# A change to a kernel

A Trainium2 kernel in Tile. Each change is traced through the code before it is run; then its result is given, and at the end why.

## The inputs

From the reference program:

~~~python
D_MODEL = 1024
BATCH = 1
SEQ = 2048
DEPTH = 1
MIX_WIDTH = D_MODEL
SB_WIDTH = D_MODEL // 2
SB_HEADS = 8
SB_HEAD_DIM = SB_WIDTH // SB_HEADS
POOL_WIDTH = MIX_WIDTH - SB_WIDTH
POOL_WINDOWS = (2, 4, 8, 16)
POOL_GROUPS = len(POOL_WINDOWS)
POOL_GROUP_DIM = POOL_WIDTH // POOL_GROUPS
IN_WIDTH = 3 * SB_WIDTH + POOL_WIDTH
D_FF = -(-8 * D_MODEL // (3 * 256)) * 256
Q_BLOCK = 128
N_MOD = 6
EPS = 1e-6
kernel_name = "hybrid_stickbreak_pool_block"
_drawn_inputs = setup_inputs
def setup_inputs(seed: int = 0) -> dict:
    key = jax.random.key(seed)
    ks = jax.random.split(key, 16)
    f32 = jnp.float32
    def nrm(k, shape, fan_in):
        return jax.random.normal(k, shape, f32) * fan_in ** -0.5
    def gain(k):
        return 1.0 + 0.05 * jax.random.normal(k, (DEPTH, D_MODEL), f32)
    return {
        "x": jax.random.normal(ks[0], (BATCH, SEQ, D_MODEL), f32),
        "c": jax.random.normal(ks[1], (BATCH, D_MODEL), f32),
        "w_cond": nrm(ks[2], (DEPTH, D_MODEL, N_MOD * D_MODEL), D_MODEL),
        "b_cond": 0.01 * jax.random.normal(ks[3], (DEPTH, N_MOD * D_MODEL), f32),
        "g_mix_pre": gain(ks[4]),
        "g_mix_post": gain(ks[5]),
        "w_in": nrm(ks[6], (DEPTH, D_MODEL, IN_WIDTH), D_MODEL),
        "w_pool": nrm(ks[7], (DEPTH, POOL_GROUPS, POOL_GROUP_DIM, POOL_GROUP_DIM), POOL_GROUP_DIM),
        "pool_scale": 1.0 + 0.1 * jax.random.normal(ks[8], (DEPTH, POOL_WIDTH), f32),
        "w_out": nrm(ks[9], (DEPTH, MIX_WIDTH, D_MODEL), MIX_WIDTH),
        "g_ffn_pre": gain(ks[10]),
        "g_ffn_post": gain(ks[11]),
        "w_gate": nrm(ks[12], (DEPTH, D_MODEL, D_FF), D_MODEL),
        "w_up": nrm(ks[13], (DEPTH, D_MODEL, D_FF), D_MODEL),
        "w_down": nrm(ks[14], (DEPTH, D_FF, D_MODEL), D_FF),
    }
def setup_inputs(seed=0):
    import zlib
    import numpy as np
    out = dict(_drawn_inputs(seed))
    spreads = {}
    factors = {'b_cond': 3.724}
    for name, (base, spread) in spreads.items():
        noise = np.random.default_rng([zlib.crc32(name.encode()), seed]).standard_normal(out[name].shape)
        drawn = base * np.exp(spread * noise) if base else spread * noise
        out[name] = __import__('jax').numpy.asarray(drawn.astype(out[name].dtype))
    for name, factor in factors.items():
        out[name] = (out[name] * factor).astype(out[name].dtype)
    return out
~~~

## The kernel

This version passes the check below.

~~~python
from contextlib import ExitStack
import concourse.bass as bass
import concourse.tile as tile
from concourse import mybir
from concourse.masks import make_identity
from concourse._compat import with_exitstack
F32 = mybir.dt.float32
F32R = mybir.dt.float32r
AF = mybir.ActivationFunctionType
ALU = mybir.AluOpType
ET = mybir.EngineType
PSUM = bass.MemoryType.PSUM
DRAM = bass.MemoryType.DRAM
P = 128
S = 2048
D = 1024
KC = D // P
HEADS = 8
DH = 64
SBW = 512
NG = 4
DFF = 2816
NF = DFF // P
TB = 512
NTB = S // TB
NT = S // P
EPS = 1e-6
NEG = -1e30
WT = 4
LAG = 2
OFF = 7
@with_exitstack
def block_kernel(ctx, tc, x, c, w_cond, b_cond, g_mix_pre, g_mix_post, w_in, w_pool,
                 pool_scale, w_out, g_ffn_pre, g_ffn_post, w_gate, w_up, w_down, out):
    nc = tc.nc
    CS, WS, WOS = nc.gpsimd, nc.gpsimd, 4
    xf = x[0]
    of = out[0]
    w_cond, w_in, w_out = w_cond[0], w_in[0], w_out[0]
    w_gate, w_up, w_down = w_gate[0], w_up[0], w_down[0]
    w_pool = w_pool[0]
    def raw(ap):
        return ap.bitcast(F32)
    def split(hi, lo, src, low=nc.vector):
        nc.scalar.copy(hi, src)
        low.tensor_tensor(lo, src, raw(hi), ALU.subtract)
    def rows(w):
        return w.rearrange("(kc p) n -> p kc n", p=P)
    def mm3(ps, terms, first=True, last=True):
        n = len(terms)
        for i, ((lh, ll), (rh, rl)) in enumerate(terms):
            nc.tensor.matmul(ps, lh, rh, start=first and i == 0, stop=False)
            nc.tensor.matmul(ps, lh, rl, start=False, stop=False)
            nc.tensor.matmul(ps, ll, rh, start=False, stop=last and i == n - 1)
    def open_pool(stack, name, bufs=1, side=None):
        kw = {"side": side} if side else {}
        return stack.enter_context(tc.tile_pool(name=name, bufs=bufs, reuse_waits="tile", **kw))
    dram = ctx.enter_context(tc.tile_pool(name="dram", bufs=1, space=DRAM))
    const = ctx.enter_context(tc.tile_pool(name="const", bufs=1))
    def dt(name, shape):
        return dram.tile(shape, F32, tag=name, name=name)
    qd = [[dt(f"qd{i}_{tb}", [2, P, TB]) for tb in range(NTB)] for i in range(4)]
    kd = [[dt(f"kd{i}_{tb}", [2, P, TB]) for tb in range(NTB)] for i in range(4)]
    vd = [dt(f"vd{i}", [TB, HEADS, P]) for i in range(NTB)]
    mtd = [dt(f"mtd{i}", [KC, P, TB]) for i in range(NTB)]
    x1d = [dt(f"x1d{i}", [P, D]) for i in range(NT)]
    h2d = [dt(f"h2d{i}", [P, KC, P]) for i in range(NT // 2)]
    f0d = [dt(f"f0d{i}", [P, TB]) for i in range(NT // 2)]
    gmd = dt("gmd", [P, D])
    gfd = dt("gfd", [P, D])
    ident = const.tile([P, P], F32, tag="ident", name="ident")
    make_identity(nc, ident)
    mhalf = const.tile([P, 1], F32, tag="mhalf", name="mhalf")
    nc.vector.memset(mhalf, -0.5)
    mods = {n: const.tile([P, KC], F32, tag=n, name=n) for n in ("am", "bm", "af", "bf")}
    def rstd_of(pool, ss, name):
        v = pool.tile([P, 1], F32, tag="rs_v", bufs=2, name=f"{name}_v")
        nc.vector.tensor_scalar(v, ss, 1.0 / D, EPS, ALU.mult, ALU.add)
        r = pool.tile([P, 1], F32, tag="rs_r", bufs=2, name=f"{name}_r")
        nc.gpsimd.tensor_tensor(r, v, mhalf, ALU.pow)
        return r
    def modulated_t(pool, new_ps, xs, a, b, name):
        for half in range(2):
            pt = new_ps(f"{name}_pt{half}")
            for j in range(4):
                kc = 4 * half + j
                nc.tensor.transpose(pt[:, j * P:(j + 1) * P], xs[:, kc * P:(kc + 1) * P], ident)
            h32 = pool.tile([P, 4, P], F32, tag="h32", bufs=2, name=f"{name}_h{half}")
            for j in range(4):
                kc = 4 * half + j
                if half:
                    nc.scalar.activation(h32[:, j, :], pt[:, j * P:(j + 1) * P], AF.Identity,
                                         bias=b[:, kc:kc + 1], scale=a[:, kc:kc + 1])
                else:
                    nc.vector.tensor_scalar(h32[:, j, :], pt[:, j * P:(j + 1) * P],
                                            a[:, kc:kc + 1], b[:, kc:kc + 1], ALU.mult, ALU.add)
            yield slice(4 * half, 4 * half + 4), h32
    ph1 = ExitStack()
    order = ExitStack()
    order.enter_context(tc.manual_schedule(engines={ET.PE, ET.Activation, ET.DVE, ET.Pool}))
    psp = ph1.enter_context(tc.tile_pool(name="ps1", bufs=2, space=PSUM, reuse_waits="tile"))
    c1 = open_pool(ph1, "c1")
    wst = open_pool(ph1, "wst", bufs=2)
    up = open_pool(ph1, "up")
    def psum(tag, bufs, name):
        return psp.tile([P, TB], F32, tag=tag, bufs=bufs, name=name)
    mm_ps = lambda name: psum("mm", 2, name)
    z_ps = lambda name: psum("z", 2, name)
    t_ps = lambda name: psum("wt", 2, name)
    av_ps = lambda name: psum("av", 2, name)
    ident_r = c1.tile([P, P], F32R, tag="ident_r", name="ident_r")
    nc.vector.tensor_copy(ident_r, ident)
    ones = c1.tile([P, P], F32, tag="ones", name="ones")
    nc.vector.memset(ones, 1.0)
    neg32 = c1.tile([P, P], F32, tag="neg32", name="neg32")
    nc.gpsimd.memset(neg32, 0.0)
    nc.gpsimd.affine_select(out=neg32, in_=neg32, compare_op=ALU.is_gt, fill=NEG, base=0,
                            pattern=[[-1, P]], channel_multiplier=1)
    neg_r = c1.tile([P, P], F32R, tag="neg_r", name="neg_r")
    nc.vector.tensor_copy(neg_r, neg32)
    rcnt = c1.tile([P, 16], F32, tag="rcnt", name="rcnt")
    for j in range(16):
        nc.gpsimd.memset(rcnt[:, j:j + 1], 1.0 / (j + 1))
    colv = c1.tile([P, 68], F32, tag="colv", name="colv")
    cs = c1.tile([P, KC], F32, tag="cs", name="cs")
    wp = [(c1.tile([P, P], F32R, tag=f"wph{g}", name=f"wph{g}"),
           c1.tile([P, P], F32R, tag=f"wpl{g}", name=f"wpl{g}")) for g in range(NG)]
    halo = [c1.tile([P, 16], F32, tag=f"halo{g}", name=f"halo{g}") for g in range(NG)]
    hts = ExitStack()
    ha = open_pool(hts, "ha", side="right")
    hb = open_pool(hts, "hb", side="right")
    pro = ExitStack()
    hc = open_pool(pro, "hc", side="right")
    tokp = open_pool(pro, "tok", bufs=2, side="right")
    condst = ExitStack()
    cond = open_pool(condst, "cond", bufs=2, side="right")
    ht = {}
    c_sb = cond.tile([P, KC], F32, tag="c", bufs=1, name="c_sb")
    nc.sync.dma_start(c_sb, c[0].rearrange("(p kc) -> p kc", p=P))
    vrows = cond.tile([P, P], F32, tag="vrows", bufs=1, name="vrows")
    nc.sync.dma_start(vrows[0:48, :], b_cond[0].rearrange("(r q) -> r q", q=P))
    nc.sync.dma_start(vrows[48:56, :], g_mix_pre[0].rearrange("(r q) -> r q", q=P))
    nc.sync.dma_start(vrows[56:64, :], g_ffn_pre[0].rearrange("(r q) -> r q", q=P))
    nc.sync.dma_start(vrows[64:68, :], pool_scale[0].rearrange("(r q) -> r q", q=P))
    nc.scalar.activation(cs, c_sb, AF.Sigmoid)
    nc.vector.tensor_tensor(cs, cs, c_sb, ALU.mult)
    tv = t_ps("tv")
    nc.tensor.transpose(tv[:, 0:68], vrows[0:68, :], ident[0:68, 0:68])
    nc.vector.tensor_copy(colv, tv[:, 0:68])
    wc_rows = w_cond.rearrange("(p kc) n -> p kc n", p=P)
    def cond_step(acc, part, kc):
        wc = cond.tile([P, D], F32, tag="wc", bufs=4, name=f"wc{part}_{kc}")
        nc.sync.dma_start(wc, wc_rows[:, kc, part * D:(part + 1) * D])
        if kc == 0:
            nc.vector.tensor_scalar_mul(acc, wc, cs[:, 0:1])
        elif part > 1 and kc % 2:
            nc.scalar.mul(wc, wc, cs[:, kc:kc + 1])
            nc.gpsimd.tensor_tensor(acc, acc, wc, ALU.add)
        else:
            nc.vector.scalar_tensor_tensor(acc, wc, cs[:, kc:kc + 1], acc, ALU.mult, ALU.add)
    def new_acc(part):
        return cond.tile([P, D], F32, tag="acc", bufs=2, name=f"acc{part}")
    def column_part(acc, part, dst):
        ps = t_ps(f"cp{part}")
        for kc in range(KC):
            nc.tensor.matmul(ps[:, kc:kc + 1], acc[:, kc * P:(kc + 1) * P], ones[:, 0:1],
                             start=True, stop=True)
        nc.vector.tensor_tensor(dst, ps[:, 0:KC], colv[:, part * KC:(part + 1) * KC], ALU.add)
    def scale_part(acc, part, dst, g0):
        column_part(acc, part, dst)
        nc.vector.scalar_tensor_tensor(dst, dst, 1.0, colv[:, g0:g0 + KC], ALU.add, ALU.mult)
    def gate_part(acc, part, g_post, dst):
        g = cond.tile([1, D], F32, tag="grow", bufs=1, name=f"gr{part}")
        nc.sync.dma_start(g, g_post)
        b = cond.tile([1, D], F32, tag="brow", bufs=1, name=f"br{part}")
        nc.sync.dma_start(b, b_cond[:, part * D:(part + 1) * D])
        o = cond.tile([P, D], F32, tag="wc", bufs=4, name=f"go{part}")
        for half in range(2):
            cols = slice(half * TB, (half + 1) * TB)
            ps = z_ps(f"gp{part}_{half}")
            nc.tensor.matmul(ps, ones, acc[:, cols], start=True, stop=False)
            nc.tensor.matmul(ps, ones[0:1, :], b[0:1, cols], start=False, stop=True)
            pg = z_ps(f"gg{part}_{half}")
            nc.tensor.matmul(pg, ones[0:1, :], g[0:1, cols], start=True, stop=True)
            nc.scalar.copy(o[:, cols], ps)
            nc.vector.tensor_tensor(o[:, cols], o[:, cols], pg, ALU.mult)
        nc.sync.dma_start(dst, o)
    def rest_of_cond():
        for part in (2, 3, 4, 5):
            acc = new_acc(part)
            for kc in range(KC):
                yield lambda: cond_step(acc, part, kc)
            if part == 2:
                yield lambda: gate_part(acc, part, g_mix_post, gmd)
            elif part == 3:
                yield lambda: column_part(acc, part, mods["bf"])
            elif part == 4:
                yield lambda: scale_part(acc, part, mods["af"], 56)
            else:
                yield lambda: gate_part(acc, part, g_ffn_post, gfd)
    def normed_rows(tb, j, xs=None):
        t0 = tb * TB + j * P
        xt = tokp.tile([P, D], F32, tag="xt", name=f"xt{tb}_{j}")
        nc.sync.dma_start(xt, xf[t0:t0 + P, :])
        if xs is None:
            xs = tokp.tile([P, D], F32, tag="xs", name=f"xs{tb}_{j}")
        ss = tokp.tile([P, 1], F32, tag="ss", name=f"ss{tb}_{j}")
        nc.scalar.activation(xs, xt, AF.Square, accum_out=ss)
        r = rstd_of(tokp, ss, f"x{tb}_{j}")
        nc.vector.tensor_scalar_mul(xs, xt, r)
        return xs
    def new_tokens(tb):
        pool = {0: ha, 1: hc, 2: hb, 3: ha}[tb]
        ht[tb] = (pool.tile([P, KC, TB], F32R, tag="hi", name=f"hth{tb}"),
                  pool.tile([P, KC, TB], F32R, tag="lo", name=f"htl{tb}"))
    def put_tokens(tb, j, xs):
        hi, lo = ht[tb]
        cols = slice(j * P, (j + 1) * P)
        for kcs, h32 in modulated_t(tokp, t_ps, xs, mods["am"], mods["bm"], f"x{tb}_{j}"):
            split(hi[:, kcs, cols], lo[:, kcs, cols], h32, nc.gpsimd if kcs.start == 0 else nc.vector)
            yield
    def token_ops(tb, normed=None):
        new_tokens(tb)
        for j in range(4):
            if normed is None:
                xs = normed_rows(tb, j)
                yield
            else:
                xs = normed[j]
            yield from put_tokens(tb, j, xs)
    def store_qk(tb, ps, dst, name):
        eh = wst.tile([P, TB], F32R, tag="eh", bufs=1, name=f"{name}_{tb}h")
        el = wst.tile([P, TB], F32R, tag="el", bufs=1, name=f"{name}_{tb}l")
        split(eh, el, ps)
        nc.sync.dma_start(dst[tb][0], raw(eh))
        nc.sync.dma_start(dst[tb][1], raw(el))
    def pool_ops(tb, ps, g):
        win = 2 << g
        u = up.tile([P, 16 + TB], F32, tag="u", name=f"u{g}_{tb}")
        def take():
            nc.scalar.copy(u[:, 16:], ps)
            nc.gpsimd.tensor_copy(u[:, 0:16], halo[g])
            nc.gpsimd.tensor_copy(halo[g], u[:, TB:TB + 16])
        yield take
        prev, step, ahead, n = u, 1, 1, 0
        while step < win:
            cur = up.tile([P, 16 + TB], F32, tag=f"us{n % 2}", name=f"us{g}_{tb}_{step}")
            yield lambda: nc.vector.tensor_tensor(cur[:, ahead:], prev[:, ahead:],
                                                  prev[:, ahead - step:16 + TB - step], ALU.add)
            prev, step, ahead, n = cur, 2 * step, ahead + 2 * step, n + 1
        m = up.tile([P, TB], F32, tag="um", name=f"um{g}_{tb}")
        def mean():
            nc.vector.scalar_tensor_tensor(m, prev[:, 16:], 1.0 / win, u[:, 16:], ALU.mult, ALU.subtract)
            if tb == 0:
                first = up.tile([P, 16], F32, tag="uf", name=f"uf{g}")
                nc.vector.tensor_tensor(first[:, 0:win], prev[:, 16:16 + win], rcnt[:, 0:win], ALU.mult)
                nc.vector.tensor_tensor(m[:, 0:win], first[:, 0:win], u[:, 16:16 + win], ALU.subtract)
        yield mean
        mh = up.tile([P, TB], F32R, tag="umh", name=f"umh{g}_{tb}")
        ml = up.tile([P, TB], F32R, tag="uml", name=f"uml{g}_{tb}")
        yield lambda: split(mh, ml, m)
        def finish():
            py = mm_ps(f"y{g}_{tb}")
            mm3(py, [(wp[g], (mh, ml))])
            y = up.tile([P, TB], F32, tag="um", name=f"uy{g}_{tb}")
            nc.vector.tensor_scalar_mul(y, py, colv[:, 64 + g:65 + g])
            nc.sync.dma_start(mtd[tb][4 + g], y)
        yield finish
    small = []
    def run_small():
        if small:
            op = next(small[0], None)
            if op is None:
                small.pop(0)
                run_small()
            else:
                op()
    base = {"q": 0, "k": SBW, "u": 3 * SBW}
    def chunk_load(chunk, th):
        kind, m = chunk
        nm = f"w{kind}{m}_{th}"
        w32 = wst.tile([P, KC, P], F32, tag="w32", name=f"{nm}_32")
        n0 = base[kind] + m * P
        nc.sync.dma_start(w32, rows(w_in)[:, :, n0:n0 + P])
        return (w32, wst.tile([P, KC, P], F32R, tag="wh", name=f"{nm}_h"),
                wst.tile([P, KC, P], F32R, tag="wl", name=f"{nm}_l"))
    def chunk_split(c, part):
        ks = slice(2 * part, 2 * part + 2)
        split(c[1][:, ks, :], c[2][:, ks, :], c[0][:, ks, :], nc.gpsimd)
    def pieces(th, chunks, tasks, loaded):
        loaded = dict(enumerate(loaded))
        for i, (n, tb) in enumerate(tasks):
            kind, m = chunks[n]
            hi, lo = ht[tb]
            nxt = tasks[i + 1][0] if i + 1 < len(tasks) else n
            if nxt != n and nxt not in loaded:
                loaded[nxt] = chunk_load(chunks[nxt], th)
                coming = loaded[nxt]
            else:
                coming = None
            w = loaded[n]
            ps = mm_ps(f"{kind}{m}_{tb}")
            for k in range(KC):
                mm3(ps, [((w[1][:, k, :], w[2][:, k, :]), (hi[:, k, :], lo[:, k, :]))],
                    first=k == 0, last=k == KC - 1)
                if coming and k % 2 == 0:
                    chunk_split(coming, k // 2)
                if k == KC - 1:
                    if kind == "u":
                        small.append(pool_ops(tb, ps, m))
                    else:
                        small.append(iter([lambda a=(tb, ps, (qd if kind == "q" else kd)[m], f"{kind}{m}"): store_qk(*a)]))
                run_small()
                yield
    def v_pieces(wvs, pool):
        for tb in range(NTB):
            hi, lo = ht[tb]
            for j in range(4):
                ps = mm_ps(f"v{tb}_{j}")
                cols = slice(j * P, (j + 1) * P)
                for k in range(KC):
                    mm3(ps, [((hi[:, k, cols], lo[:, k, cols]), (wvs[0][:, k, :], wvs[1][:, k, :]))],
                        first=k == 0, last=k == KC - 1)
                    if k == KC - 1:
                        small.append(iter([lambda a=(tb, j, ps, pool): store_v(*a)]))
                    run_small()
                    yield
    def store_v(tb, j, ps, pool):
        ve = pool.tile([P, HEADS, 2, DH], F32R, tag="ve", name=f"ve{tb}_{j}")
        split(ve[:, :, 0, :], ve[:, :, 1, :], ps.rearrange("p (h d) -> p h d", d=DH))
        nc.sync.dma_start(vd[tb][j * P:(j + 1) * P], raw(ve.rearrange("p h l d -> p h (l d)")))
    def drain_small():
        while small:
            run_small()
    def weave(main, sides):
        for n, _ in enumerate(main):
            for ops, first, every in sides:
                if n >= first and (n - first) % every == 0:
                    next(ops, None)
        for ops, _, _ in sides:
            for _ in ops:
                pass
    def rest_of_cond_ops():
        for op in rest_of_cond():
            op()
            yield
    chunks = [("u", g) for g in range(NG)] + [(kind, hp) for hp in range(4) for kind in "qk"]
    early = [hb.tile([P, 4, D], F32, tag=tag, name=f"early_{tag}") for tag in ("hi", "lo")]
    for g in range(NG):
        nc.gpsimd.memset(halo[g], 0.0)
    new_tokens(0)
    ready = [normed_rows(0, j, early[0][:, j, :]) for j in range(4)]
    loaded = [chunk_load(chunks[0], 0)]
    acc0, acc1 = new_acc(0), new_acc(1)
    for kc in range(KC):
        cond_step(acc0, 0, kc)
        if kc % 2:
            chunk_split(loaded[0], kc // 2)
    column_part(acc0, 0, mods["bm"])
    for kc in range(KC):
        cond_step(acc1, 1, kc)
    scale_part(acc1, 1, mods["am"], 48)
    loaded.append(chunk_load(chunks[1], 0))
    ready1 = []
    for j in range(4):
        for _ in put_tokens(0, j, ready[j]):
            pass
        chunk_split(loaded[1], j)
        ready1.append(normed_rows(1, j, early[1][:, j, :]))
    for g in range(NG):
        w32 = cond.tile([P, P], F32, tag="wp32", name=f"wp32_{g}")
        nc.sync.dma_start(w32, w_pool[g])
        split(wp[g][0], wp[g][1], w32, nc.gpsimd)
    tasks = [(0, 0), (1, 0), (0, 1), (1, 1)] + [(n, tb) for n in range(2, len(chunks)) for tb in range(2)]
    token1 = token_ops(1, ready1)
    next(token1)
    weave(pieces(0, chunks, tasks, loaded),
          [(token1, 0, 2), (rest_of_cond_ops(), 26, 3), (token_ops(2), 100, 6)])
    drain_small()
    condst.close()
    wvp = open_pool(pro, "wv", bufs=2, side="right")
    wvs = (wvp.tile([P, KC, SBW], F32R, tag="wvh", bufs=1, name="wvh"),
           wvp.tile([P, KC, SBW], F32R, tag="wvl", bufs=1, name="wvl"))
    for j in range(4):
        cols = slice(j * P, (j + 1) * P)
        w32 = wst.tile([P, KC, P], F32, tag="w32", name=f"wv32_{j}")
        nc.sync.dma_start(w32, rows(w_in)[:, :, 2 * SBW + j * P:2 * SBW + (j + 1) * P])
        split(wvs[0][:, :, cols], wvs[1][:, :, cols], w32)
    weave(v_pieces(wvs, wvp), [(token_ops(3), 34, 4)])
    drain_small()
    pro.close()
    att = open_pool(ph1, "att", bufs=2)
    kv = {}
    def block_loads(h, tb):
        hp, j = h // 2, h % 2
        r = slice(j * DH, (j + 1) * DH)
        kt = att.tile([P, TB], F32R, tag="kt", bufs=6, name=f"kt{h}_{tb}")
        vt = att.tile([P, 4, P], F32R, tag="vt", bufs=6, name=f"vt{h}_{tb}")
        kv[h, tb] = kt, vt
        qt = att.tile([P, 2, TB], F32R, tag="qt", name=f"qt{h}_{tb}")
        for l in range(2):
            half = slice(l * DH, (l + 1) * DH)
            nc.sync.dma_start(raw(qt[half]), qd[hp][tb][:, r, :].rearrange("l d t -> d l t"))
            nc.sync.dma_start(raw(kt[half]), kd[hp][tb][l, r, :])
        nc.sync.dma_start(raw(vt), vd[tb][:, h, :].rearrange("(b p) e -> p b e", p=P))
        return qt
    qts, prevs, avs, wss = {}, {}, {}, {}
    def weights_step(u, i):
        h, tb, sc = u
        diag = sc == tb
        kt, qt = kv[h, sc][0], qts[h, tb]
        L = (i + 1) * P if diag else TB
        nm = f"{h}_{tb}_{sc}_{i}"
        z = z_ps(f"z{nm}")
        keys = kt[:, 0:L]
        nc.tensor.matmul(z[:, 0:L], qt[:, 0, i * P:(i + 1) * P], keys, start=True, stop=False)
        nc.tensor.matmul(z[:, 0:L], qt[:, 1, i * P:(i + 1) * P], keys, start=False, stop=not diag)
        if diag:
            nc.tensor.matmul(z[:, i * P:L], ident_r, neg_r, start=False, stop=True)
        sg = att.tile([P, TB], F32, tag="sg", bufs=5, name=f"sg{nm}")
        nc.scalar.activation(sg[:, 0:L], z[:, 0:L], AF.Sigmoid, scale=0.125)
        nc.scalar.activation(z[:, 0:L], z[:, 0:L], AF.Sigmoid, scale=-0.125)
        pr = att.tile([P, TB + 1], F32, tag="pr", bufs=6, name=f"pr{nm}")
        if diag:
            nc.vector.memset(pr[:, L:L + 1], 1.0)
        else:
            nc.vector.tensor_copy(pr[:, L:L + 1], prevs[i][:, 0:1])
        nc.vector.tensor_tensor_scan(pr[:, 0:L][:, ::-1], z[:, 0:L][:, ::-1], sg[:, 0:L],
                                     pr[:, L:L + 1], ALU.mult, ALU.bypass)
        w = att.tile([P, TB], F32, tag="w", bufs=OFF + 4, name=f"w{nm}")
        nc.gpsimd.tensor_tensor(w[:, 0:L], sg[:, 0:L], pr[:, 1:L + 1], ALU.mult)
        prevs[i] = pr
        wss.setdefault(u, []).append(w)
    def turn_step(u, b):
        h, tb, sc = u
        i0 = b if sc == tb else 0
        lo0 = i0 * P
        nm = f"{h}_{tb}_{sc}_{b}"
        wt = t_ps(f"wt{nm}")
        for i in range(i0, 4):
            nc.tensor.transpose(wt[:, i * P:(i + 1) * P], wss[u][i][:, b * P:(b + 1) * P], ident)
        wh = att.tile([P, TB], F32R, tag="wth", bufs=WT, name=f"wth{nm}")
        wl = att.tile([P, TB], F32R, tag="wtl", bufs=WT, name=f"wtl{nm}")
        split(wh[:, lo0:], wl[:, lo0:], wt[:, lo0:])
        return wh, wl, lo0
    def values_step(u, b, wh, wl, lo0):
        h, tb, sc = u
        hp, j = h // 2, h % 2
        first = sc == tb and b == 0
        last = sc == 0 and b == 3
        if first:
            avs[h, tb] = av_ps(f"av{h}_{tb}")
        av = avs[h, tb]
        vb = kv[h, sc][1][:, b, :]
        nc.tensor.matmul(av[:, lo0:], vb, wh[:, lo0:], start=first, stop=False)
        nc.tensor.matmul(av[:, lo0:], vb, wl[:, lo0:], start=False, stop=last)
        if last:
            o1 = att.tile([DH, TB], F32, tag="o1", bufs=1, name=f"o1_{h}_{tb}")
            nc.scalar.copy(o1, av[DH:P, :])
            nc.vector.tensor_tensor(o1, av[0:DH, :], o1, ALU.add)
            nc.sync.dma_start(mtd[tb][hp, j * DH:(j + 1) * DH, :], o1)
    def unit_loads(u):
        h, tb, sc = u
        if sc == tb:
            qts[h, tb] = block_loads(h, tb)
    chunks = []
    for hp in range(4):
        chunks += [("q", hp), ("k", hp)]
        chunks += [("u", g) for g in {1: (0, 1), 3: (2, 3)}.get(hp, ())]
    def fillers():
        first = chunk_load(chunks[0], 1)
        for part in range(4):
            chunk_split(first, part)
        yield from pieces(1, chunks, [(n, tb) for n in range(len(chunks)) for tb in (2, 3)], [first])
        while small:
            run_small()
            yield
    fill = fillers()
    N_PIECES = 8 * 2 * len(chunks) + 10
    units = [(h, tb, sc) for h in range(HEADS) for tb in range(NTB) for sc in range(tb, -1, -1)]
    area = [2.5 if tb == sc else 4.0 for _, tb, sc in units]
    opst = ExitStack()
    wo, wo_next = None, 0
    END = 68
    START = 34
    for _ in range(START):
        next(fill)
    taken = START
    steps = [(u, i) for u in units for i in range(4)]
    waiting = []
    spent = 0.0
    for n in range(len(steps) + OFF):
        if n < len(steps):
            u, i = steps[n]
            if i == 0:
                unit_loads(u)
            weights_step(u, i)
            spent += 2.5 if u[1] == u[2] else 4.0
        if len(waiting) > LAG:
            values_step(*waiting.pop(0))
        if n >= OFF:
            u, b = steps[n - OFF]
            waiting.append((u, b, *turn_step(u, b)))
        goal = START + (N_PIECES - START) * spent / (4 * sum(area[:END]))
        while fill is not None and taken < goal:
            taken += 1
            if next(fill, 0) == 0:
                fill = None
        if fill is None and wo is None:
            hts.close()
            wop = open_pool(opst, "wo", side="right")
            wo = [(wop.tile([P, D], F32R, tag=f"woh{k}", name=f"woh{k}"),
                   wop.tile([P, D], F32R, tag=f"wol{k}", name=f"wol{k}")) for k in range(KC)]
        elif wo is not None and wo_next < KC and n % WOS == 0:
            w32 = wst.tile([P, D], F32, tag="w32", name=f"wo32_{wo_next}")
            nc.sync.dma_start(w32, w_out[wo_next * P:(wo_next + 1) * P, :])
            split(wo[wo_next][0], wo[wo_next][1], w32, WS)
            wo_next += 1
    for a in waiting:
        values_step(*a)
    assert fill is None and wo_next == KC
    order.close()
    ph1.close()
    psf = ctx.enter_context(tc.tile_pool(name="psf", bufs=8, space=PSUM, reuse_waits="tile"))
    f_ps = lambda name: psf.tile([P, TB], F32, tag="mm", name=name)
    ring = open_pool(ctx, "ring", bufs=2)
    SBT = S // 2
    NTS = SBT // P
    def ring_w(src, n):
        w32 = ring.tile([P, KC * P], F32, tag="w32", name=f"{n}_32")
        nc.sync.dma_start(w32.rearrange("p (k n) -> p k n", k=src.shape[1]), src)
        wh = ring.tile([P, KC * P], F32R, tag="wh", name=f"{n}_h")
        wl = ring.tile([P, KC * P], F32R, tag="wl", name=f"{n}_l")
        split(wh, wl, w32)
        return [w.rearrange("p (k n) -> p k n", k=src.shape[1]) for w in (wh, wl)]
    def new_h2(stack, sb):
        pool = open_pool(stack, f"h2{sb}")
        return (pool.tile([P, KC, SBT], F32R, tag="hi", name=f"h2h{sb}"),
                pool.tile([P, KC, SBT], F32R, tag="lo", name=f"h2l{sb}"))
    h2st = ExitStack()
    h2 = new_h2(h2st, 0)
    op2st = ExitStack()
    op = open_pool(op2st, "op2", bufs=2)
    gm = op.tile([P, D], F32, tag="gm", bufs=1, name="gm")
    nc.sync.dma_start(gm, gmd)
    def mix(T):
        tb, cols = T // 4, slice((T % 4) * P, (T % 4 + 1) * P)
        m32 = op.tile([P, KC, P], F32, tag="m32", bufs=1, name=f"m32_{T}")
        nc.sync.dma_start(m32, mtd[tb][:, :, cols].rearrange("k p t -> p k t"))
        mh = op.tile([P, KC, P], F32R, tag="mh", name=f"mh_{T}")
        ml = op.tile([P, KC, P], F32R, tag="ml", name=f"ml_{T}")
        split(mh, ml, m32)
        xt = op.tile([P, D], F32, tag="xt", bufs=3, name=f"xr{T}")
        nc.sync.dma_start(xt, xf[T * P:(T + 1) * P, :])
        pss = []
        for nh in range(2):
            ps = f_ps(f"mix{T}_{nh}")
            cs2 = slice(nh * TB, (nh + 1) * TB)
            mm3(ps, [((mh[:, k, :], ml[:, k, :]), (wo[k][0][:, cs2], wo[k][1][:, cs2])) for k in range(KC)])
            pss.append(ps)
        return xt, pss
    def after_mix(T, xt, pss):
        ss = op.tile([P, 2], F32, tag="ss", name=f"mss{T}")
        x1 = op.tile([P, D], F32, tag="x1", name=f"x1_{T}")
        halves = [slice(nh * TB, (nh + 1) * TB) for nh in range(2)]
        for nh in range(2):
            nc.scalar.activation(x1[:, halves[nh]], pss[nh], AF.Square, accum_out=ss[:, nh:nh + 1])
        nc.vector.tensor_tensor(ss[:, 0:1], ss[:, 0:1], ss[:, 1:2], ALU.add)
        r = rstd_of(op, ss[:, 0:1], f"mr{T}")
        for nh in range(2):
            nc.vector.scalar_tensor_tensor(x1[:, halves[nh]], pss[nh], r, gm[:, halves[nh]], ALU.mult, ALU.mult)
            nc.gpsimd.tensor_tensor(x1[:, halves[nh]], x1[:, halves[nh]], xt[:, halves[nh]], ALU.add)
        nc.sync.dma_start(x1d[T], x1)
        xs = op.tile([P, D], F32, tag="xt", bufs=3, name=f"x1s{T}")
        s2 = op.tile([P, 1], F32, tag="s2", name=f"s2_{T}")
        nc.scalar.activation(xs, x1, AF.Square, accum_out=s2)
        r2 = rstd_of(op, s2, f"fr{T}")
        nc.vector.tensor_scalar_mul(xs, x1, r2)
        return xs
    def put_h2(T, xs):
        cols = slice(T * P, (T + 1) * P)
        for kcs, h32 in modulated_t(op, f_ps, xs, mods["af"], mods["bf"], f"f{T}"):
            if T < NTS:
                split(h2[0][:, kcs, cols], h2[1][:, kcs, cols], h32)
            else:
                nc.sync.dma_start(h2d[T - NTS][:, kcs, :], h32)
    late = []
    for T in range(NT):
        m = mix(T)
        if T == NT - 1:
            opst.close()
        late.append((T, after_mix(T, *m)))
        if len(late) > 1:
            put_h2(*late.pop(0))
    def gate_up(sb, h2, G, tmp, before=None):
        for f in range(NF):
            pr = {}
            for wname, src in (("g", w_gate), ("u", w_up)):
                wh, wl = ring_w(rows(src)[:, :, f * P:(f + 1) * P], f"w{wname}{sb}_{f}")
                for tb in range(2):
                    cols = slice(tb * TB, (tb + 1) * TB)
                    ps = f_ps(f"ff{wname}{sb}_{f}_{tb}")
                    mm3(ps, [((wh[:, k, :], wl[:, k, :]), (h2[0][:, k, cols], h2[1][:, k, cols])) for k in range(KC)])
                    if wname == "g":
                        s = tmp.tile([P, TB], F32, tag="s", bufs=2, name=f"s{sb}_{f}_{tb}")
                        nc.scalar.activation(s, ps, AF.Silu)
                        pr[tb] = s
                    else:
                        nc.vector.tensor_tensor(G[:, f, cols], pr[tb], ps, ALU.mult)
    def down(sb, G, tmp, dn, between=None):
        gf = dn.tile([P, D], F32, tag="gf", bufs=1, name=f"gf{sb}")
        nc.sync.dma_start(gf, gfd)
        ss = dn.tile([P, NTS, 2], F32, tag="fss", bufs=1, name=f"fss{sb}")
        wd_rows = w_down.rearrange("(f p) n -> p f n", p=P)
        def first_half(t, ps):
            y = dn.tile([P, D], F32, tag="y", bufs=(2, 5)[sb], name=f"y0{sb}_{t}")
            nc.vector.tensor_copy(y[:, 0:TB], ps)
            nc.sync.dma_start(f0d[t], y[:, 0:TB])
            nc.scalar.activation(y[:, TB:], y[:, 0:TB], AF.Square, accum_out=ss[:, t, 0:1])
            nc.vector.tensor_scalar(ss[:, t, 0:1], ss[:, t, 0:1], 1.0 / D, EPS, ALU.mult, ALU.add)
        def fetch(t):
            x1 = dn.tile([P, D], F32, tag="x1", name=f"x1b{sb}_{t}")
            nc.sync.dma_start(x1, x1d[sb * NTS + t])
            y = dn.tile([P, D], F32, tag="y", bufs=(2, 5)[sb], name=f"y1{sb}_{t}")
            nc.sync.dma_start(y[:, 0:TB], f0d[t])
            return x1, y
        def norm(t, ps, x1, y):
            nc.scalar.activation(y[:, TB:], ps, AF.Square, accum_out=ss[:, t, 1:2])
            nc.vector.scalar_tensor_tensor(ss[:, t, 1:2], ss[:, t, 1:2], 1.0 / D, ss[:, t, 0:1], ALU.mult, ALU.add)
            nc.gpsimd.tensor_tensor(ss[:, t, 0:1], ss[:, t, 1:2], mhalf, ALU.pow)
        def finish(t, ps, x1, y):
            T = sb * NTS + t
            r = ss[:, t, 0:1]
            nc.vector.scalar_tensor_tensor(y[:, TB:], ps, r, gf[:, TB:], ALU.mult, ALU.mult)
            nc.vector.tensor_tensor(y[:, TB:], y[:, TB:], x1[:, TB:], ALU.add)
            nc.sync.dma_start(of[T * P:(T + 1) * P, TB:], y[:, TB:])
            nc.vector.scalar_tensor_tensor(y[:, 0:TB], y[:, 0:TB], r, gf[:, 0:TB], ALU.mult, ALU.mult)
            add = nc.vector if T == NT - 1 else nc.gpsimd
            add.tensor_tensor(y[:, 0:TB], y[:, 0:TB], x1[:, 0:TB], ALU.add)
            nc.sync.dma_start(of[T * P:(T + 1) * P, 0:TB], y[:, 0:TB])
        def g_split(pool, bufs, f, th):
            cols = slice(th * TB, (th + 1) * TB)
            gh = pool.tile([P, TB], F32R, tag="gh", bufs=bufs, name=f"gh{sb}_{nh}_{f}_{th}")
            gl = pool.tile([P, TB], F32R, tag="gl", bufs=bufs - 1, name=f"gl{sb}_{nh}_{f}_{th}")
            split(gh, gl, G[:, f, cols])
            return gh, gl
        def add_block(ps, i, f, g, w):
            cols = slice(i * P, (i + 1) * P)
            mm3(ps, [((g[0][:, cols], g[1][:, cols]), (w[0][:, f % 2, :], w[1][:, f % 2, :]))],
                first=f == 0, last=f == NF - 1)
        for nh in range(2):
            pss = [f_ps(f"dn{sb}_{nh}_{t}") for t in range(NTS)]
            held = 4 if sb == 1 and nh == 1 else 0
            kept = []
            for fp in range(NF // 2):
                w = ring_w(wd_rows[:, 2 * fp:2 * fp + 2, nh * TB:(nh + 1) * TB], f"wd{sb}_{nh}_{fp}")
                for f in (2 * fp, 2 * fp + 1):
                    if f >= NF - held:
                        kept.append((f, [g_split(dn, 2 * held + 1, f, th) for th in range(2)], w))
                        continue
                    for th in range(2):
                        g = g_split(tmp, 3, f, th)
                        for i in range(4):
                            add_block(pss[4 * th + i], i, f, g, w)
            if nh == 0 and between is not None:
                between()
            if nh == 0:
                for t in range(NTS):
                    first_half(t, pss[t])
                continue
            ahead = (1, 5)[sb]
            ready = [fetch(t) for t in range(ahead)]
            late = []
            with tc.manual_schedule(engines={ET.Activation, ET.DVE, ET.Pool}) if sb == 1 else ExitStack():
                for t in range(NTS):
                    for f, g, w in kept:
                        add_block(pss[t], t % 4, f, g[t // 4], w)
                    norm(t, pss[t], *ready[0])
                    late.append((t, pss[t], *ready.pop(0)))
                    if len(late) > sb:
                        finish(*late.pop(0))
                    if t + ahead < NTS:
                        ready.append(fetch(t + ahead))
                for a in late:
                    finish(*a)
    gst = ExitStack()
    put_h2(*late.pop(0))
    op2st.close()
    tmp = open_pool(gst, "tmp", side="right")
    gpool = open_pool(gst, "G", side="right")
    for sb in range(2):
        G = gpool.tile([P, NF, SBT], F32, tag="G", name=f"G{sb}")
        gate_up(sb, h2, G, tmp)
        h2st.close()
        with ExitStack() as dst:
            if sb == 0:
                h2st = ExitStack()
                h2 = new_h2(h2st, 1)
            dn = open_pool(dst, f"dn{sb}", bufs=(1, 5)[sb])
            def load_h2():
                for t in range(NTS):
                    hs = dn.tile([P, D], F32, tag="y", bufs=(2, 5)[sb], name=f"h2s{t}").rearrange("p (k t) -> p k t", k=KC)
                    nc.sync.dma_start(hs, h2d[t])
                    split(h2[0][:, :, t * P:(t + 1) * P], h2[1][:, :, t * P:(t + 1) * P], hs)
            down(sb, G, tmp, dn, load_h2 if sb == 0 else None)
    h2st.close()
    gst.close()
_INS = ["x", "c", "w_cond", "b_cond", "g_mix_pre", "g_mix_post", "w_in", "w_pool", "pool_scale",
        "w_out", "g_ffn_pre", "g_ffn_post", "w_gate", "w_up", "w_down"]
_OUT = ((1, S, D), "float32")
def kernel(**inputs):
    import numpy as _np
    import concourse.bacc as _bacc
    from concourse.bass_utils import run_bass_kernel_spmd as _run
    nc = _bacc.Bacc("TRN2", target_bir_lowering=False, num_devices=1)
    arrays, args = {}, []
    for name in _INS:
        a = _np.ascontiguousarray(inputs[name])
        arrays[f"in_{name}_dram"] = a
        args.append(nc.dram_tensor(f"in_{name}_dram", a.shape, mybir.dt.from_np(a.dtype), kind="ExternalInput").ap())
    o = nc.dram_tensor("out_0_dram", _OUT[0], F32, kind="ExternalOutput").ap()
    with tile.TileContext(nc) as tc:
        block_kernel(tc, *args, o)
    r = _run(nc, [arrays], core_ids=[0])
    return r.results[0]["out_0_dram"]
~~~

## The check

Each version is built for the chip and then run in the instruction-level simulator with its race detector on. The run must end, and the outputs must be finite and agree with the reference within bounds. A version can fail by a data race, a semaphore race, a deadlock, NaN or inf, wrong values, a read of memory that it has not written, or a refusal by the build. The simulator fills memory that was never written with NaN and refuses most reads of bytes that still belong to an earlier tile. Tile gives a tile its slot at its first write; tiles of one tag take their slots in the order in which the code first writes them, while other ready work may be reordered; a deadlock over slots is found when the kernel is built. The race detector takes semaphore waits and drains, with what follows from them, as order. Queue order serves between TensorE's matmuls and transposes, except in the row-tile case below; on another engine it does not order a compute instruction's write after an earlier compute instruction's read, whatever the distance. It also counts as data races, when nothing orders them, two engines on one PSUM bank and 32-partition quadrant, reads included; two matmuls from different row tiles of one tiling mode into one bank and quadrant; and two Pool instructions in which different Q7 cores both read or both write the same 16 partitions, the cores being counted from each operand's start partition. A wait on an engine's compute instruction covers its earlier compute instructions. Most reads of SBUF or PSUM bytes last written under another tensor's name are refused, padding included.

## Change 1, to the kernel above

~~~diff
--- before.py
+++ after.py
@@ -26,6 +26,7 @@
 NT = S // P
 EPS = 1e-6
 NEG = -1e30
+YGAP = 2
 WT = 4
 LAG = 2
 OFF = 7
@@ -85,7 +86,7 @@
             for j in range(4):
                 kc = 4 * half + j
                 nc.tensor.transpose(pt[:, j * P:(j + 1) * P], xs[:, kc * P:(kc + 1) * P], ident)
-            h32 = pool.tile([P, 4, P], F32, tag="h32", bufs=2, name=f"{name}_h{half}")
+            h32 = pool.tile([P, 4, P], F32, tag="h32", bufs=3, name=f"{name}_h{half}")
             for j in range(4):
                 kc = 4 * half + j
                 if half:
@@ -135,6 +136,7 @@
     condst = ExitStack()
     cond = open_pool(condst, "cond", bufs=2, side="right")
     ht = {}
+    lows = []
     c_sb = cond.tile([P, KC], F32, tag="c", bufs=1, name="c_sb")
     nc.sync.dma_start(c_sb, c[0].rearrange("(p kc) -> p kc", p=P))
     vrows = cond.tile([P, P], F32, tag="vrows", bufs=1, name="vrows")
@@ -190,6 +192,8 @@
             acc = new_acc(part)
             for kc in range(KC):
                 yield lambda: cond_step(acc, part, kc)
+            for _ in range(1):
+                yield lambda: None
             if part == 2:
                 yield lambda: gate_part(acc, part, g_mix_post, gmd)
             elif part == 3:
@@ -217,8 +221,16 @@
         hi, lo = ht[tb]
         cols = slice(j * P, (j + 1) * P)
         for kcs, h32 in modulated_t(tokp, t_ps, xs, mods["am"], mods["bm"], f"x{tb}_{j}"):
-            split(hi[:, kcs, cols], lo[:, kcs, cols], h32, nc.gpsimd if kcs.start == 0 else nc.vector)
+            eng = nc.gpsimd if kcs.start == 0 else nc.vector
+            def low(h=hi[:, kcs, cols], l=lo[:, kcs, cols], src=h32, eng=eng):
+                nc.scalar.copy(h, src)
+                eng.tensor_tensor(l, src, raw(h), ALU.subtract)
+            lows.append(low)
+            if len(lows) > 1:
+                lows.pop(0)()
             yield
+        if j == 3:
+            lows.pop(0)()
     def token_ops(tb, normed=None):
         new_tokens(tb)
         for j in range(4):
@@ -259,6 +271,8 @@
         mh = up.tile([P, TB], F32R, tag="umh", name=f"umh{g}_{tb}")
         ml = up.tile([P, TB], F32R, tag="uml", name=f"uml{g}_{tb}")
         yield lambda: split(mh, ml, m)
+        for _ in range(YGAP):
+            yield lambda: None
         def finish():
             py = mm_ps(f"y{g}_{tb}")
             mm3(py, [(wp[g], (mh, ml))])
@@ -326,7 +340,7 @@
                     run_small()
                     yield
     def store_v(tb, j, ps, pool):
-        ve = pool.tile([P, HEADS, 2, DH], F32R, tag="ve", name=f"ve{tb}_{j}")
+        ve = pool.tile([P, HEADS, 2, DH], F32R, tag="ve", bufs=1, name=f"ve{tb}_{j}")
         split(ve[:, :, 0, :], ve[:, :, 1, :], ps.rearrange("p (h d) -> p h d", d=DH))
         nc.sync.dma_start(vd[tb][j * P:(j + 1) * P], raw(ve.rearrange("p h l d -> p h (l d)")))
     def drain_small():
@@ -374,19 +388,25 @@
     tasks = [(0, 0), (1, 0), (0, 1), (1, 1)] + [(n, tb) for n in range(2, len(chunks)) for tb in range(2)]
     token1 = token_ops(1, ready1)
     next(token1)
+    wvs = []
+    def v_weight_ops():
+        condst.close()
+        pool = open_pool(pro, "wv", bufs=2, side="right")
+        wvs.extend((pool, pool.tile([P, KC, SBW], F32R, tag="wvh", bufs=1, name="wvh"),
+                    pool.tile([P, KC, SBW], F32R, tag="wvl", bufs=1, name="wvl")))
+        for j in range(4):
+            cols = slice(j * P, (j + 1) * P)
+            w32 = pool.tile([P, KC, P], F32, tag="wv32", bufs=1, name=f"wv32_{j}")
+            nc.sync.dma_start(w32, rows(w_in)[:, :, 2 * SBW + j * P:2 * SBW + (j + 1) * P])
+            yield
+            for part in range(4):
+                ks = slice(2 * part, 2 * part + 2)
+                split(wvs[1][:, ks, cols], wvs[2][:, ks, cols], w32[:, ks, :])
+                yield
     weave(pieces(0, chunks, tasks, loaded),
-          [(token1, 0, 2), (rest_of_cond_ops(), 26, 3), (token_ops(2), 100, 6)])
+          [(token1, 0, 2), (rest_of_cond_ops(), 26, 3), (token_ops(2), 100, 6), (v_weight_ops(), 150, 2)])
     drain_small()
-    condst.close()
-    wvp = open_pool(pro, "wv", bufs=2, side="right")
-    wvs = (wvp.tile([P, KC, SBW], F32R, tag="wvh", bufs=1, name="wvh"),
-           wvp.tile([P, KC, SBW], F32R, tag="wvl", bufs=1, name="wvl"))
-    for j in range(4):
-        cols = slice(j * P, (j + 1) * P)
-        w32 = wst.tile([P, KC, P], F32, tag="w32", name=f"wv32_{j}")
-        nc.sync.dma_start(w32, rows(w_in)[:, :, 2 * SBW + j * P:2 * SBW + (j + 1) * P])
-        split(wvs[0][:, :, cols], wvs[1][:, :, cols], w32)
-    weave(v_pieces(wvs, wvp), [(token_ops(3), 34, 4)])
+    weave(v_pieces(wvs[1:], wvs[0]), [(token_ops(3), 34, 4)])
     drain_small()
     pro.close()
     att = open_pool(ph1, "att", bufs=2)
~~~

### Trace

1. The hunks in order.
 - `YGAP = 2` is a new constant.
 - `h32` goes from 2 to 3 buffers in both pools that call `modulated_t` (tok and op2), 2 KiB more each.
 - `lows` is a list of deferred token splits.
 - `rest_of_cond` gains one empty op per part.
 - `put_tokens` defers each split by one half and pops the last at `j == 3`.
 - `pool_ops` gains `YGAP` empty ops before `finish`, whose `py` uses PSUM tag "mm" (2 slots).
 - `ve` drops to one buffer.
 - `v_weight_ops` closes cond, opens wv and splits the V weights inside the first weave, with a new 4 KiB `wv32`.
 - The old V-weight block is removed.

2. Space for tok and wv.
 - Left side: const is about 0.7 KiB. c1 has four 512 B squares, eight `wp` of 512 B, and colv, rcnt, cs and halos, about 6.6 KiB. wst is eh 2 + el 2 + 3×8 = 28 KiB. up is 3×2112 + 3×2048 + 64 = 12544 B. The sum is near 48 KiB.
 - Right side: ha, hb and hc take 96 KiB. tok takes 8 + 8 + 6 KiB plus under 256 B.
 - wv takes 16 + 16 + 4 + 4 = 40 KiB, the same as before (32 plus two `ve`).
 - In bytes: left 720 + 6,800 + 28,672 + 12,544 = about 48,740. Right 98,304 + 22,528 + 200 + 40,960 = 161,992. The total is near 210,730, against about 208 KiB (about 212,800). It fits.

3. Space for op2. ring 24, h2 64, wo 64, and op2 at gm 4 + m32 4 + mh/ml 16 + xt 12 + x1 8 + h32 6 = 50 KiB. With const and the small tiles this is about 203 KiB. It fits, since the Trainium skill puts usable SBUF at about 208 KiB per partition.

4. Is a deferred low split ever lost or late?
 - For tb 0 all eight halves run, each pops its predecessor, and `if j == 3: lows.pop(0)()` empties the list.
 - token1 has yielded once before the weave. Its eighth yield falls at n=12 and the final pop at n=14. ht[1] is first read by task (0, 1) at piece 16.
 - token_ops(2) ends on its 13th call at n=172, before V.
 - token_ops(3) runs n=34..82. ht[0] is last read at piece 31 of V, and ht[3] is first read at piece 96.
 - `low` binds its slices and `h32` as defaults, and three `h32` slots cover the one held back. This closes.

5. Does `condst.close()` come too early? rest_of_cond has 4×(8+1+1) = 40 ops from n=26 in steps of 3, the last at n=143. `v_weight_ops` starts at 150. cond is the top pool on the right, so wv opens legally above tok. The pieces run to n=191, and the 20 yields of `v_weight_ops` from 150 in steps of 2 end by 190. This closes.

6. Now the effect of `for _ in range(YGAP): yield lambda: None`. `run_small()` performs one op per piece, first in first out, and a task has 8 pieces. Op counts are take, log2(win) adds, mean, split, 2 gaps, finish: 7, 8, 9 and 10 for g = 0..3. Without the gaps none exceeds 8. Question: does the queue fall behind, and does `py` then compete for "mm" slots?

7. Tasks by number: T0..T3 are u0, u1, u0, u1; T4, T5 are u2; T6, T7 are u3; T8 is q0 on tb 0; T9 is q0 on tb 1. Task Tt occupies pieces 8t..8t+7 and appends its generator at 8t+7, before that piece's `run_small()`.
 - T0 ops run at pieces 7..13, T1 15..22, T2 23..29, T3 31..38: in step.
 - T4 runs 39..47. T5, appended at 47, runs 48..56. T6, appended at 55, runs 57..66. T7, appended at 63, runs 67..76.
 - T8, appended at 71, waits until piece 77.

 The queue does fall behind.

8. Piece 56: T7's first matmul has taken a slot, ps of T6 holds the other, and T5's `py` needs one. T6's `take` comes at piece 57. Its only read of ps is `nc.scalar.copy(u[:, 16:], ps)` on ScalarE. Nothing on ScalarE between depends on `py`, and T5's `u` was last read by mean at 52. So ScalarE can run the take, free the slot and let `py` proceed. The same holds at piece 66: T6's `py` waits for T7's take at 67. Both close, given that order is kept per engine.

9. Piece 76: T7's `finish` emits `py = mm_ps(...)` and then `nc.vector.tensor_scalar_mul(y, py, ...)`.
 - Slots: T9 began at piece 72 and its ps is still accumulating (k=4). The other slot is ps of T8, complete at piece 71 but not yet evacuated.
 - T8's only evacuation is `store_qk` at piece 77: `split(eh, el, ps)`, which is a ScalarE copy followed by `low.tensor_tensor(lo, src, raw(hi), ALU.subtract)` with `low=nc.vector`. So ps of T8 is released only after a VectorE instruction.

10. Can that subtract run before the `py` multiply? `manual_schedule(engines={ET.PE, ET.Activation, ET.DVE, ET.Pool})` holds VectorE to code order, and the multiply (piece 76) stands before the subtract (piece 77). The chain is:
 - multiply waits for `py`'s matmuls;
 - `py` waits for a slot of "mm";
 - T8's slot waits for the subtract;
 - the subtract waits behind the multiply on VectorE.

 T9's slot cannot help: its matmuls k=5..7 stand behind `py` on TensorE. The cycle closes on itself and timing plays no part.

11. Check of the one way out: is a slot otherwise free at piece 76? T6's `py` (piece 66) had the slot that T9 took at 72, after its multiply. "mm" is `psum("mm", 2, name)`, exactly two. Other PSUM tags are separate, two each, eight banks in all. No third slot exists.

12. Remaining places. `ve` with one buffer only serializes each store before the next split, and its DMA is not behind a blocked engine. The empty ops in rest_of_cond touch no memory. New operands (`wv32` slices, the two engines for `low`) are SBUF on VectorE, GpSimd or ScalarE, so none puts PSUM on GpSimd.

13. Weighing: space, token order, pool closing and the new V-weight splits all close. The fault is the slot cycle at piece 76, caused by T7's `finish` slipping past the end of T8 while T8's VectorE reader is queued behind it. It holds on every schedule that keeps code order on VectorE and TensorE, and the build meets it while allotting slots. The forecast is a deadlock.

Verdict before the run: it deadlocks (chance of passing: 5 in 100).

### Result

The version deadlocked.

~~~text
DeadlockException: Deadlock detected!
Tile xt2_2_1595 (needed by I-1596, InstDMACopy from kernel.py::208) is waiting for a slot of tag 'xt' of pool 'tok' (bufs=2); all of that tag's slots are held by xt2_0_1309, xt2_1_1447.
Tile y3_1_1155 (needed by I-1156, InstMatmult from kernel.py::53) is waiting for a slot of tag 'mm' of pool 'ps1' (bufs=2); all of that tag's slots are held by q0_0_1065, q0_1_1124.
Tile wc4_4_1298 (needed by I-1299, InstDMACopy from kernel.py::155) is waiting for a slot of tag 'wc' of pool 'cond' (bufs=4); all of that tag's slots are held by wc4_0_1222, wc4_1_1247, wc4_2_1264, wc4_3_1284.
Tile wq2_0_32_1470 (needed by I-1471, InstDMACopy from kernel.py::298) is waiting for a slot of tag 'w32' of pool 'wst' (bufs=2); all of that tag's slots are held by wk1_0_32_1338, wq1_0_32_1234.
If the tiles on a line above must be live at the same time, raise bufs= for their tag or give some of them another tag.
  line 742, in kernel: with tile.TileContext(nc) as tc:
~~~

## Trying a fix

Steps 9 and 10 found this fault: `y3_1_1155` is T7's `py`, and the holders `q0_0_1065` and `q0_1_1124` are T8's and T9's `ps`. Each generator must fit a task's 8 pieces; capping the gap does that and keeps it where room exists.

~~~diff
--- before.py
+++ after.py
@@ -272,5 +272,5 @@
         ml = up.tile([P, TB], F32R, tag="uml", name=f"uml{g}_{tb}")
         yield lambda: split(mh, ml, m)
-        for _ in range(YGAP):
+        for _ in range(min(YGAP, 3 - g)):
             yield lambda: None
         def finish():
~~~

The op counts become 7, 8, 8 and 8. T6 runs at pieces 55..62 and T7 at 63..70, so T7's `py` comes before T9's first matmul and uses the slot that T7's own take freed at 63. T8 stores at 71. The fillers follow the same bound, and their last drain stays as long as before the change. No space is added; the remaining risk is the near-full tok and wv stage or a fault hidden behind this one. Chance of passing: 88 in 100.

The patched version passed the check.

The run confirms that capping the gap removes the cycle, which the build had met before any simulation; nothing was run on a chip. The patch cures the fault for the check, with no added wait, and gives up one empty op for g = 2 and both for g = 3. "must fit a task's 8 pieces" is too strong: step 8 shows lagging `py` calls that close. Having `run_small()` emit the evacuation of a finished task's `ps` ahead of an older task's late `finish`, though after that task's `mean`, should also break the cycle and keep the gaps.

## Why change 1 failed

The rule is that a tile whose slot is freed only by a later instruction of an engine held to code order deadlocks when an earlier instruction there waits for that slot. It comes from the two "mm" buffers, `manual_schedule` and the message. Before the change the op counts were 5 to 8, so every `finish` ran within the 8 pieces served before the next task's evacuation. The 'xt', 'wc' and 'w32' lines are likely downstream.

On a chip. The build stops while the instructions are being ordered, so no program exists and nothing reaches a chip.

The trace in hindsight. Steps 7, 9 and 10 decided it. Recounted and agreeing: 57..66 for T6, 67..76 for T7, 77 for q0's store, 40 condition ops ending at n=143, and token_ops(2) ending at n=172. Step 8's closing of pieces 56 and 66 is consistent with the message, which names no earlier y tile. The patched version keeps the deferred token splits, the early V weights and the single `ve`, so its pass supports steps 2 to 5 and 12. No second fault showed.

To carry over. When no-op delays are added to a FIFO that also evacuates PSUM tiles, count ops per task against the service rate, and check at each late allocation whether every holder's release stands, directly or through what it needs, behind an instruction that waits for the new tile on an engine held to code order. A release is safe where neither it nor what it needs stands behind such an instruction, as in step 8.
